# A change to a kernel

A Trainium2 kernel in raw Bass for eight cores. Each change is traced through the code before it is run; then its result is given, and at the end why.

## The inputs

From the reference program:

~~~python
D_MODEL = 1024
BATCH = 1
SEQ = 512
DEPTH = 1
N_META = 16
N_HEADS = 16
N_KV_HEADS = 4
HEAD_DIM = 64
Q_GROUP = N_HEADS // N_KV_HEADS
WINDOW = 128
BLOCK = 128
SSM_WIDTH = D_MODEL // 2
SSM_GROUP_CH = 16
SSM_GROUPS = SSM_WIDTH // SSM_GROUP_CH
SSM_STATE = 64
N_DIR = 2
DT_MIN = 1e-3
DT_MAX = 1e-1
D_FF = 2816
EPS = 1e-6
NEG = -1e30
ATTN_Q = N_HEADS * HEAD_DIM
ATTN_KV = N_KV_HEADS * HEAD_DIM
SPLITS = [ATTN_Q, ATTN_Q + ATTN_KV, ATTN_Q + 2 * ATTN_KV,
          ATTN_Q + 2 * ATTN_KV + SSM_WIDTH,
          ATTN_Q + 2 * ATTN_KV + SSM_WIDTH + D_MODEL]
IN_COLS = ATTN_Q + 2 * ATTN_KV + SSM_WIDTH + 2 * D_MODEL
kernel_name = "hybrid_s5_swa_macaron_encoder"
~~~

The reference program's inputs, by name, type and shape, before any split over the cores:

~~~text
x: float32 [1, 512, 1024]
meta_tokens: float32 [16, 1024]
ffn1_norm: float32 [1, 1024]
ffn1_w_gate: float32 [1, 1024, 2816]
ffn1_w_up: float32 [1, 1024, 2816]
ffn1_w_down: float32 [1, 2816, 1024]
mix_norm: float32 [1, 1024]
w_in: float32 [1, 1024, 4096]
ssm_lam_re: float32 [1, 2, 32, 64]
ssm_lam_im: float32 [1, 2, 32, 64]
ssm_log_dt: float32 [1, 2, 32]
ssm_b_re: float32 [1, 2, 32, 64, 16]
ssm_b_im: float32 [1, 2, 32, 64, 16]
ssm_c_re: float32 [1, 2, 32, 16, 64]
ssm_c_im: float32 [1, 2, 32, 16, 64]
ssm_d: float32 [1, 512]
ssm_w_glu: float32 [1, 512, 512]
attn_sink: float32 [1, 16]
w_branch_ssm: float32 [1, 512, 1024]
w_branch_attn: float32 [1, 1024, 1024]
w_out: float32 [1, 1024, 1024]
ffn2_norm: float32 [1, 1024]
ffn2_w_gate: float32 [1, 1024, 2816]
ffn2_w_up: float32 [1, 1024, 2816]
ffn2_w_down: float32 [1, 2816, 1024]
final_norm: float32 [1024]
~~~

## The kernel

This version passes the check below. Parts that the changes do not touch are left out, as marked.

~~~python
import math
from contextlib import ExitStack
import numpy as np
import concourse.bass as bass
from concourse import mybir
F32 = mybir.dt.float32
F32R = mybir.dt.float32r
ALU = mybir.AluOpType
ACT = mybir.ActivationFunctionType
AX = mybir.AxisListType
CORES = 8
P = 128
# ... lines 13 to 15 left out
T = META + SEQ
# ... lines 17 to 25 left out
HALVES = [slice(0, KD // 2), slice(KD // 2, KD)]
# ... lines 27 to 33 left out
GROUPS, STATE, CH = 32, 64, 16
SSM = GROUPS * CH
KS = SSM // P
GB = P // CH
CHUNK = 8
NCH = T // CHUNK
OCH = OWN // CHUNK
# ... lines 41 to 82 left out
LAGS = 2 * CHUNK - 1
# ... lines 84 to 89 left out
MADE = [*range(1, KS), 0]
# ... lines 91 to 107 left out
    slot, before, last = [], [], {}
# ... lines 109 to 113 left out
        before.append(last.get(n, OPENED[n] if n in (S_HI, S_HI + 1, S_X) else None))
# ... lines 115 to 133 left out
def build(nc, tokens, key_distance, ssm_mask, ffn1_norm, ffn1_w_gate, ffn1_w_up, ffn1_w_down, mix_norm, w_in,
# ... lines 135 to 137 left out
    with ExitStack() as ctx:
        def sb(name, shape, dt=F32, stack=ctx):
            return stack.enter_context(nc.sbuf_tensor(name, shape, dt))
# ... lines 141 to 163 left out
        k_odd = probs_area[:, 0:LAGS * 4 * CH].rearrange("p (l q c) -> p l q c", l=LAGS, q=4)
# ... lines 165 to 175 left out
        own_group = sb("own_group", [P, GB, CH])
# ... lines 177 to 200 left out
        kern = sb("kern", [P, 2, GB, CHUNK, CH], stack=made)
        with ExitStack() as s1:
# ... lines 203 to 206 left out
            lags = sb("lags", [P, KS, LAGS, CH], stack=s1)
            cT = sb("cT", [P, KS, 2, P], stack=s1)
            cpw = sb("cpw", [P, 2, GROUPS, CHUNK], stack=s1)
            t1 = sb("t1", [P, 2, T], stack=s1)
            t2 = sb("t2", [P, 2, T], stack=s1)
            bb = sb("bb", [P, 3, GB, CH], stack=s1)
            bb_pair = sb("bb_pair", [P, 2, GB, 2, CH], stack=s1)
# ... lines 214 to 220 left out
        bpw = prm[:, 0:2 * CHUNK].rearrange("p r g -> p (r g)").rearrange("p (q g k) -> p q g k", q=2, g=GROUPS)
        bpw_made = tmp[:].rearrange("p q k -> p (q k)")[:, 0:2 * GROUPS * CHUNK]
# ... lines 223 to 226 left out
        with ExitStack() as s2:
            w1b = [w1[:]]
            W = kern[:].rearrange("p q g s c -> p (q g s c)").rearrange("p (n g t k) -> p n g t k", n=4, g=GB, t=CHUNK)
            scan_tmp = sb("scan_tmp", [P, 4, GB, NCH], stack=s2)
            ta, tb = scan_tmp[:, 0:2], scan_tmp[:, 2:4]
            uT = scan_tmp[:].rearrange("p q g k -> p (q g k)").rearrange("p (b s k) -> p b s k", b=KS, s=CHUNK)
            U = sb("U", [P, GROUPS, NCH], stack=s2)
            w1b.append(sb("w1b", [P, 2, GB, P], stack=s2)[:])
            q_area = sb("q_area", [P, LAGS * 4 * CH + 9 * GB // 2 * CH], stack=s2)
            ev_q = q_area[:, 0:2 * 512].rearrange("p (b n) -> p b n", b=2)
            k_even = q_area[:, 0:LAGS * 4 * CH].rearrange("p (l q c) -> p l q c", l=LAGS, q=4)
            c_pair = q_area[:, LAGS * 4 * CH:].rearrange("p (n j q c) -> p n j q c", n=3, j=GB // 2, q=3)
            uo = sb("uo", [P, KS, CHUNK, OCH], stack=s2)
# ... lines 240 to 278 left out
        u_dram = nc.dram_tensor("u_regroup", [KS, GB, CH, CHUNK, NCH], F32, kind="Internal").ap()
# ... lines 280 to 296 left out
        u_mm, u_ready, k_mm, k_ready, v_ready = (sem(n) for n in ("u_mm", "u_ready", "k_mm", "k_ready", "v_ready"))
        u_out, u_in = ([sem(f"{n}{i}") for i in (0, 1)] for n in ("u_out", "u_in"))
# ... lines 299 to 314 left out
        F, B = slice(0, STATE), slice(STATE, P)
        def tile(t):
            return slice(t * P, min((t + 1) * P, T))
# ... lines 318 to 372 left out
        def _(sp):
# ... lines 374 to 397 left out
            for half in (0, 1):
                cols = slice(half * D // 2, (half + 1) * D // 2)
# ... lines 400 to 455 left out
        def _(pool):
# ... lines 457 to 494 left out
            step(pool.affine_select(out=own_group[:], in_=own_group[:], compare_op=ALU.is_ge, fill=0.0, base=0,
                                    pattern=[[-CH, GB], [0, CH]], channel_multiplier=1))
            step(pool.affine_select(out=own_group[:], in_=own_group[:], compare_op=ALU.is_ge, fill=0.0, base=CH - 1,
                                    pattern=[[CH, GB], [0, CH]], channel_multiplier=-1))
# ... lines 499 to 544 left out
            ts(tn(M0), tn(A_), 0.35, ALU.is_le)
            ts(tn(M1), tn(A_), -0.35, ALU.is_ge)
            tt(tn(M0), tn(M0), tn(M1), ALU.mult)
            ts(tn(M1), tn(M0), -1.0, ALU.mult, 1.0, ALU.add)
            pool.wait_ge(act_small_done, 2)
            ts(tn(EXPA), tn(EXPA), 1.0, ALU.subtract)
            tt(tn(EXPA), tn(EXPA), tn(M1), ALU.mult)
            tt(tn(E1), tn(E1), tn(M0), ALU.mult)
            tt(tn(E1), tn(E1), tn(EXPA), ALU.add)
            tt(tn(COSM1), tn(SINH), tn(SINH), ALU.mult)
            ts(tn(COSM1), tn(COSM1), -2.0, ALU.mult)
            ts(tn(COS), tn(COSM1), 1.0, ALU.add)
            ts(tn(ER), tn(E1), 1.0, ALU.add)
            tt(tn(LBR), tn(ER), tn(COS), ALU.mult)
            tt(tn(LBI), tn(ER), tn(SINR), ALU.mult)
            tt(tn(X_), tn(E1), tn(COS), ALU.mult)
            tt(tn(X_), tn(X_), tn(COSM1), ALU.add)
            tt(tn(DEN), tn(LR), tn(LR), ALU.mult)
            tt(tn(M0), tn(LI), tn(LI), ALU.mult)
            tt(tn(DEN), tn(DEN), tn(M0), ALU.add)
            tt(tn(CR), tn(X_), tn(LR), ALU.mult)
            tt(tn(M0), tn(LBI), tn(LI), ALU.mult)
            tt(tn(CR), tn(CR), tn(M0), ALU.add)
            tt(tn(CI), tn(LBI), tn(LR), ALU.mult)
            tt(tn(M0), tn(X_), tn(LI), ALU.mult)
            tt(tn(CI), tn(CI), tn(M0), ALU.subtract)
            tt(tn(R8), tn(ER), tn(ER), ALU.mult)
            tt(tn(R8), tn(R8), tn(R8), ALU.mult)
            tt(tn(R8), tn(R8), tn(R8), ALU.mult)
            powers(PW, tn(LBR), tn(LBI))
            u1, u2, tmp2 = [tn(COS), tn(SINR)], [tn(X_), tn(U2I)], [tn(M0), tn(M1)]
            cmul(u2, u1, u1, tmp2)
            cmul(u1, u2, u2, tmp2)
            cmul(u2, u1, u1, tmp2)
            powers(UB, u2[0], u2[1])
            powers(UA, tn(UB + 8), tn(UB + 17))
            pool.sem_inc(powers_ready, 1)
            for i in range(KS):
                if i + 1 < KS:
                    pool.wait_ge(ct_mm, i + 1)
                    pool.wait_ge(bb_ready, i + 1)
                    state_params(i + 1)
                pool.wait_ge(phase_ready, i + 1)
                pool.dma_start(phase_dram[MADE[i]], sums[:]).then_inc(phase_kept, 16)
                if i < KS - 1:
                    pool.wait_ge(w1_ev, 2 * i + 2)
                    pool.dma_start(w1_dram[MADE[i]], w1_row).then_inc(w1_kept, 16)
            def spread_decay(i):
                par = i % 2
                after(pool, sx_ready, i - 1)
                step(pool.tensor_copy(decay[:, par],
                                      prm[:, R8, i * GB:(i + 1) * GB].unsqueeze(2).to_broadcast([P, GB, NCH])))
                pool.memset(decay[:, par, :, 0:1], 0.0).then_inc(decay_ready, 1)
            def input_kernel_in(i):
                after(pool, sin_mm, 2 * i - 2)
                pool.dma_start(w1b[i % 2].rearrange("p q g n -> p (q g n)"), w1_dram[i]).then_inc(w1_in[i % 2], 16)
            def phases_in(i):
                after(pool, sx_ready, i - 1)
                pool.dma_start(eb[:, i % 2].rearrange("p q g k -> p (q g k)"), phase_dram[i]).then_inc(phase_in[i % 2], 16)
            def lag_blocks(i):
                after(pool, y_mm, i - 1)
                pool.tensor_tensor((k_even, k_odd)[i % 2],
                                   lags[:, MADE.index(i)].unsqueeze(2).to_broadcast([P, LAGS, 4, CH]),
                                   group_pick[:].unsqueeze(1).unsqueeze(3).to_broadcast([P, LAGS, 4, CH]), ALU.mult)
            def pair_c(i):
                after(pool, y_mm, i)
                for n in (0, 1):
                    pool.tensor_copy(c_pair[:, n, :, 0::2, :],
                                     cT[:, MADE.index(i), n].rearrange("p (j q c) -> p j q c", j=GB // 2, q=2))
                pool.tensor_scalar(c_pair[:, 2, :, 0::2, :],
                                   cT[:, MADE.index(i), 1].rearrange("p (j q c) -> p j q c", j=GB // 2, q=2),
                                   -1.0, None, ALU.mult).then_inc(c_paired, 1)
            token_rstd(1)
            pool.wait_ge(chunk_done, C_U)
            all_kept(pool)
            phases_in(0)
            input_kernel_in(1)
            phases_in(1)
            spread_decay(0)
            spread_decay(1)
# ... lines 625 to 630 stand in the diff
            lag_blocks(0)
            pair_c(0)
            input_kernel_in(3)
            phases_in(2)
            spread_decay(2)
            pool.wait_ge(chunk_done, C_V + 1)
            lag_blocks(1)
            phases_in(3)
            spread_decay(3)
            pair_c(1)
            lag_blocks(2)
            pair_c(2)
            lag_blocks(3)
            pair_c(3)
            for s in own:
                pool.wait_ge(s["var_ready"], 1)
                pool.tensor_tensor(rstd_o[:], var_o[:], expo[:], ALU.pow).then_inc(s["rstd_ready"], 1)
        @block.tensor
        def _(pe):
            def chunk_ready(c):
                if in_parts(c):
                    pe.wait_ge(w_hi, part_of(c) + 2)
                    pe.wait_ge(w_lo, part_of(c) + 2)
                else:
                    pe.wait_ge(w_loaded[SLOT[c]], LOAD * FILLS[c])
            def half_of(k):
                return slice(k % 2 * OWN, (k % 2 + 1) * OWN)
            def stand(bank, c, t0, nk, x_hi, x_lo, ready=None, from_k=0, beside=None, every=1):
                for k in range(nk):
                    if ready is not None:
                        pe.wait_ge(ready, from_k + k + 1)
                    cols = slice((t0 + every * k) * P, (t0 + every * k + 1) * P)
                    for n, (w, xt) in enumerate(((hi(c), x_hi), (hi(c), x_lo), (left(c), x_hi))):
                        for a in (0, 1):
                            ins = pe.matmul(PS[:, bank + a, 0:HALF], w[:, cols],
                                            xt[:, k, a * HALF:(a + 1) * HALF],
                                            start=k == 0 and n == 0, stop=k == nk - 1 and n == 2)
                        if beside is not None and 3 * k + n < 3 * nk - 1:
                            beside(3 * k + n)
                return ins
            def stream(bank, c, x, nk, first, last):
                for k in range(nk):
                    ins = pe.matmul(PS[half_of(k), bank, :], x(k), raw(c)[:, k * 512:(k + 1) * 512],
                                    start=first and k < 2, stop=last and k >= nk - 2)
                return ins
            def wide(banks, c, x, k0, width=D, to=0):
                for n, bank in enumerate(banks):
                    cols = slice(n * 512, min((n + 1) * 512, width))
                    o = to if cols.stop - cols.start < 512 else 0
                    for k in (0, 1):
                        ins = pe.matmul(PS[half_of(k), bank, o:o + cols.stop - cols.start], x(2 * k0 + k),
                                        raw(c)[:, k * width + cols.start:k * width + cols.stop], start=k0 == 0, stop=k0 == 3)
                return ins
            def turn(b):
                pe.wait_ge(ev_ready, b + 1)
                for j in range(4):
                    o = TR_COL[b] + j * OWN
                    for h in (0, 1):
                        cols = slice((2 * j + h) * OWN, (2 * j + h + 1) * OWN)
                        ins = pe.matmul(PS[half_of(h), TR_BANK[b], o:o + OWN], (ev_q if b < B_GATE else ev)[:, b % 2, cols], fold[:], start=True, stop=True)
                ins.then_inc(tr_mm, 1)
            def sum_squares(n):
                s = norms[n]
                pe.wait_ge(s["sum_ready"], KD + 1)
                for t in range(FULL + 1):
                    cols = tile(t)
                    ins = pe.matmul(PS[0:cols.stop - cols.start, ssq_bank(n), t:t + 1], ssum[:, cols], ones[:, 0:1],
                                    start=True, stop=True)
                ins.then_inc(s["ssq_mm"], 1)
            def spread_rstd(n):
                s = norms[n]
                pe.wait_ge(s["diag_ready"], 1)
                for t in range(FULL):
                    pe.matmul(PS[:, 6, tile(t)], ones[:], diag[:, t, :], start=True, stop=True)
                pe.matmul(PS[:, 7, 0:REST], ones[0:REST, :], diag[0:REST, FULL, 0:REST], start=True, stop=True
                          ).then_inc(s["bcast_mm"], 1)
            def ssm_evacuated(c):
                for i, stage in ssm_slots(c):
                    if stage == 0:
                        pe.wait_ge(ct_ev, i + 1)
# ... lines 711 to 730 left out
            def ssm_lags(c, h):
                banks = ssm_banks(c)
                for i, stage in ssm_slots(c):
# ... lines 734 to 737 left out
                    for ri in (0, 1):
                        for j in range(GB // 2):
                            for dr, part in enumerate((B, F)):
                                pe.matmul(PS[2 * CH * j:2 * CH * (j + 1), banks[dr], 0:P],
# ... lines 742 to 845 left out
            def value_tile(t):
                bank, o = value_at(t)
                back = slice(T - WINDOW, T)
# ... lines 849 to 866 left out
            def ssm_input(i):
                par = i % 2
                after(pe, w1_in[par], 16 * ((i + 1) // 2))
                pe.wait_ge(u_in[i // 2], 16 * CHUNK)
                after(pe, sin_ev, 6 * i)
                for ri, bank in ((0, 6), (1, 0)):
                    for g in range(GB):
                        for part in (F, B):
                            ins = pe.matmul(PS[part, bank + g // 4, (g % 4) * NCH:(g % 4 + 1) * NCH],
                                            w1b[par][:, ri, g, part], U[:, i * GB + g, :], start=True, stop=True)
                    ins.then_inc(sin_mm, 1)
            def ssm_output(i):
# ... lines 879 to 882 left out
                for lag in (0, *range(1 - CHUNK, 0), *range(1, CHUNK)):
                    n, t0, s0 = CHUNK - abs(lag), max(lag, 0), max(-lag, 0)
                    for h in (0, 1):
                        part = slice(h * OWN, (h + 1) * OWN)
                        pe.matmul(PS[part, 4, i * OWN + t0 * OCH:i * OWN + (t0 + n) * OCH],
                                  (k_even, k_odd)[i % 2][part, lag + CHUNK - 1].rearrange("p q c -> p (q c)"),
                                  uo[part, i, s0:s0 + n, :].rearrange("p s k -> p (s k)"), start=lag == 0, stop=False)
                pe.wait_ge(ahead_ready, i + 1)
                for m in (0, 1):
                    for n, c in enumerate((0, 0, 1, 2)):
                        for j in range(GB // 2):
                            ins = pe.matmul(PS[2 * CH * j:2 * CH * (j + 1), 4, i * OWN:(i + 1) * OWN],
# ... lines 895 to 898 left out
            def scores(t):
# ... lines 900 to 903 left out
                for n in range(3):
                    for b in (0, 1):
                        part = slice(b * DH, (b + 1) * DH)
# ... lines 907 to 916 left out
            def values(t):
# ... lines 918 to 921 left out
                dims = slice((2 * a + b) * DH, (2 * a + b + 1) * DH)
                for j in range(KTILES):
                    for r in (0, 1):
                        own = slice(r * OWN, (r + 1) * OWN)
# ... lines 926 to 1068 left out
        def _(act):
# ... lines 1070 to 1098 left out
            def ssm_kernels(c, stages):
                banks = ssm_banks(c)
                for i, stage in ssm_slots(c):
# ... lines 1102 to 1113 left out
                    if stage == 6:
# ... lines 1115 to 1117 left out
                        for dr, dst, src in ((0, 0, CH), (1, 8 * CH, 0)):
                            act.activation(lags[:, i].rearrange("p l c -> p (l c)")[:, dst:dst + 7 * CH], PS[:, banks[dr], src:src + 7 * CH], ACT.Copy
                                           ).then_inc(krow_ev, 1)
            def late_constants():
                with nc.allow_non_contiguous_dma("gains and parameters, a few KB"):
                    for n, g in enumerate((mix_norm[0], ffn2_norm[0], final_norm)):
                        act.dma_start(gains[:, n + 1, :], g.rearrange("(k p) -> p k", p=P)).then_inc(const_loaded, 16)
                    act.wait_ge(consts_made, 1)
                    act.dma_start(dskip[:], ssm_d[0].rearrange("(b p) -> p b", p=P)).then_inc(const_loaded, 16)
                    for b in (0, 1):
                        act.dma_start(negsink[b * OWN:(b + 1) * OWN, :],
                                      attn_sink.rearrange("o (t b) -> b o t", b=2)[b].to_broadcast([OWN, TILES])
                                      ).then_inc(const_loaded, 16)
                act.dma_start(mask[:], ssm_mask).then_inc(const_loaded, 16)
            def up_step(f):
                c, b = c_up(f), f % 2
                if f > 1:
                    split_hi(c + 1)
                if f == 0:
                    act.wait_ge(lam_tr, 1)
                    act.activation(prm[:, LR:LI + 1].rearrange("p q g -> p (q g)"), PS[:, 5, 0:2 * GROUPS], ACT.Copy)
                    act.activation(tn(DT), PS[:, 5, 2 * GROUPS:3 * GROUPS], ACT.Exp).then_inc(act_small_done, 1)
                    late_constants()
                    split_hi(c + 2)
                    rstd_out(0)
                ssm_kernels(c, (0,))
                act.wait_ge(gate_scaled, f + 1)
                act.activation(t1[:, b], t1[:, b], ACT.Silu).then_inc(silu_done, 1)
                ssm_kernels(c, (4, 6))
                act.wait_ge(gg_ready, f + 1)
                if f == FH:
                    act.wait_ge(chunk_done, c_down(0, KD - 1) + 1)
                act.activation(gh[:, f % FH, :], t2[:, b], ACT.Copy).then_inc(gh_ready, 1)
            def down_step(half, m):
                c = c_down(half, m)
                split_hi(c + 1)
                ssm_kernels(c, (0, 4, 6))
                if half == 1:
                    norm_hi(1, m, down_added, KD + m + 1)
                    norm_square(1, m)
            with nc.allow_non_contiguous_dma("gains and parameters, a few KB"):
                act.dma_start(gains[:, 0, :], ffn1_norm[0].rearrange("(k p) -> p k", p=P)).then_inc(gain_loaded, 16)
                for q, lam in enumerate((ssm_lam_re, ssm_lam_im)):
                    act.dma_start(lam_raw[:, q], lam[0].rearrange("d g p -> g d p")).then_inc(lam_loaded, 16)
                act.dma_start(dt_raw, ssm_log_dt[0].rearrange("d g -> g d")).then_inc(lam_loaded, 16)
            act.wait_ge(consts_made, 1)
            act.activation(first_copy[:], expo[:], ACT.Copy)
            act.wait_ge(gain_loaded, 16)
            for k in range(KD):
                if k == KD - 1:
                    act.wait_ge(w_loaded[SLOT[0]], LOAD)
                    act.activation(hi(0)[:, KD * P:CW], raw(0)[:, KD * P:CW], ACT.Copy).then_inc(w_hi, 1)
                if k % 2:
                    act.wait_ge(x_tr, k + 1)
                    act.wait_ge(x_even, k // 4 * 2 + 1)
                    act.activation(hT[:, k, 0:FULL * P], PS[:, x_bank(k), :], ACT.Copy).then_inc(x_odd, 1)
                    norm_hi(0, k, x_odd, k // 2 + 1)
                else:
                    norm_hi(0, k, x_even, k // 2 + 1)
                if k == 3:
                    act.wait_ge(half_loaded, 16)
                    act.activation(hi(0)[:, 0:KD * P], raw(0)[:, 0:KD * P], ACT.Copy).then_inc(w_hi, 1)
                    norm_square(0, 0)
                    norm_square(0, 1)
                if k == 5:
                    norm_square(0, 2)
            norm_square(0, 3)
            split_hi(1)
            for k in range(KD // 2, KD):
                norm_square(0, k)
            for half in (0, 1):
                for f in range(half * FH, (half + 1) * FH):
                    up_step(f)
                    if f == 1:
                        act.wait_ge(const_loaded, 112)
                        act.wait_ge(act_small, 1)
                        act.activation(tn(EXPA), tn(A_), ACT.Exp)
                        act.activation(tn(SINH), tn(RH), ACT.Sin)
                        act.activation(tn(SINR), tn(R_), ACT.Sin).then_inc(act_small_done, 1)
                for m in range(KD):
                    down_step(half, m)
            def regroup_out(i):
# ... lines 1200 to 1217 stand in the diff
            all_kept(act)
# ... lines 1219 to 1225 stand in the diff
                    act.wait_ge(sin_mm, 2 * i + ri + 1)
                    def src(part):
                        return PS[part, bank:bank + 2, 0:4 * NCH].rearrange("p a (g k) -> p a g k", g=4)
                    def dst(part, cols):
                        return sin_[part, i % 2, ri, :, cols].rearrange("p (a g) k -> p a g k", a=2)
                    act.activation(dst(F, slice(0, NCH - OCH)), src(F)[:, :, :, OCH:NCH], ACT.Copy).then_inc(sin_ev, 1)
                    act.activation(dst(F, slice(NCH - OCH, NCH)), src(F)[:, :, :, 0:OCH], ACT.Copy).then_inc(sin_ev, 1)
                    act.activation(dst(B, slice(None, None, -1)), src(B), ACT.Copy).then_inc(sin_ev, 1)
            def queries(a):
                act.wait_ge(tr_mm, a + 1)
                act.activation(qT[:, a].rearrange("p r n -> p (r n)"), PS[:, TR_BANK[a], 0:QG * OWN], ACT.Copy,
                               scale=DH ** -0.5).then_inc(q_ready, 1)
            def gates_out(n):
                act.wait_ge(tr_mm, B_GATE + n + 1)
                act.activation(gsig[:, 4 * n:4 * (n + 1), :].rearrange("p m n -> p (m n)"),
                               PS[:, TR_BANK[B_GATE + n], 0:4 * OWN], ACT.Copy).then_inc(gates_ev, 1)
            def y_out():
                act.wait_ge(y_mm, KS)
                act.activation(y1, PS[:, 4, 0:KS * OWN], ACT.Copy).then_inc(y_ev, 1)
            def exps(t):
                act.wait_ge(negm_ready, t + 1)
                row = sc[:, t % 3, :]
                act.activation(row, row, ACT.Exp, bias=negm[:, t:t + 1], accum_out=rs[:, t:t + 1])
                act.activation(sk[:, t:t + 1], sk[:, t:t + 1], ACT.Exp).then_inc(exp_done, 1)
            def values_out():
                act.wait_ge(rk_mm, 1)
                act.wait_ge(chunk_done, C_V + 1)
                act.activation(rcol[:, FULL + 1:FULL + 3], PS[:, 5, 256:258], ACT.Copy).then_inc(rk_ready, 1)
                act.wait_ge(rk_ready, 1)
                for t in range(KTILES):
                    bank, o = value_at(t)
                    ins = act.activation(vt[:, t, :], PS[:, bank, o:o + KVH * DH], ACT.Copy, scale=value_rstd(t))
                ins.then_inc(v_ready, 1)
            queries(0)
            queries(1)
            state_inputs(0)
            state_inputs(1)
            values_out()
            state_inputs(2)
            evacuate(B_GATE)
            evacuate(B_GATE + 1)
            state_inputs(3)
            gates_out(0)
            gates_out(1)
            exps(0)
            y_out()
            for t in range(TILES):
                if t + 1 < TILES:
                    exps(t + 1)
                if t == 2:
                    evacuate(B_GATE + 2)
                    evacuate(B_GATE + 3)
                if t in (3, 4):
                    gates_out(t - 1)
                act.wait_ge(t_mm, t + 1)
                after(act, pv_mm, t - 1)
                act.activation(pt[:, t % 2].rearrange("p j n -> p (j n)"), PS[:, 7, 0:KEYS], ACT.Copy).then_inc(pt_act, 1)
                if t == 1:
                    act.wait_ge(gelu_arg, 1)
                    act.activation(arg[:], arg[:], ACT.Exp, scale=-GELU_SCALE).then_inc(gelu_exp, 1)
                if t == TILES - 1:
                    evacuate(B_GLU)
            act.wait_ge(pv_mm, TILES)
            act.activation(yas[:], PS[:, 4, :].rearrange("p (m n) -> p m n", m=KD), ACT.Copy).then_inc(yas_ready, 1)
            act.wait_ge(tr_mm, B_GLU + 1)
            act.activation(sig[:].rearrange("p b n -> p (b n)"), PS[:, 5, KS * OWN:2 * KS * OWN], ACT.Sigmoid).then_inc(glu_sig, 1)
            act.activation(gsig, gsig, ACT.Sigmoid).then_inc(gates_sig, 1)
            for b in (B_BA, B_BA + 1, B_BS, B_BS + 1, B_OUT, B_OUT + 1):
                evacuate(b)
            for p in range(PAIRS):
                act.wait_ge(tr_mm, gate_block(p) + 1)
                after(act, gg2, p - 1)
                gate = slice(0, 4 * OWN if p < PAIRS - 1 else 2 * OWN)
                act.activation(f1[:, p % 2, gate], PS[:, TR_BANK[gate_block(p)], gate], ACT.Silu).then_inc(silu2, 1)
            for n in (0, 1):
                evacuate(B_DOWN2 + n)
        @block.vector
        def _(ve):
            link = Chain(ve, dve_chain)
            def as_f32(ap):
# ... lines 1306 to 1347 left out
            big = [P, GB // 2, CHUNK, CH]
            def table(k):
                return [prm[:, k + 9 * q:k + 9 * q + 9] for q in (0, 1)]
            def ssm_setup():
# ... lines 1352 to 1359 left out
                for q in (0, 1):
                    for dst, part, order in ((cpw, F, slice(1, 9)), (cpw, B, slice(8, 0, -1)),
                                             (by_state, F, slice(7, None, -1)), (by_state, B, slice(0, 8))):
# ... lines 1363 to 1365 left out
            halves = [slice(h * GB // 2, (h + 1) * GB // 2) for h in (0, 1)]
            t4 = [tmp[:, q, 0:GB * P // 2].rearrange("p (g s c) -> p g s c", g=GB // 2, s=CHUNK) for q in (0, 1)]
            def b_bar(i):
                gs = slice(MADE[i] * GB, (MADE[i] + 1) * GB)
                ve.wait_ge(ssm_in, i * 128 + 128)
                after(ve, lag_mm, i)
                coef = [prm[:, k, gs].unsqueeze(2).to_broadcast([P, GB, CH]) for k in (CR, CI)]
# ... lines 1373 to 1379 left out
            def own_lag0(i):
# ... lines 1381 to 1385 left out
                ve.tensor_reduce(lags[:, i, CHUNK - 1, :], own.rearrange("p (g c) -> p c g", g=GB), AX.X, ALU.add
                                 ).then_inc(lag0_ready, 1)
                ve.wait_ge(lag0_ready, i + 1)
            def phases(i):
                gs = slice(MADE[i] * GB, (MADE[i] + 1) * GB)
# ... lines 1391 to 1393 left out
                cmul([phase[:, q].rearrange("p g (j l) -> p g j l", l=8) for q in (0, 1)],
                     [ua[q][:, :, gs].rearrange("p j g -> p g j").unsqueeze(3).to_broadcast(es) for q in (0, 1)],
                     [ub[q][:, 0:8, gs].rearrange("p l g -> p g l").unsqueeze(2).to_broadcast(es) for q in (0, 1)],
# ... lines 1397 to 1401 left out
            def groups(i, h):
                return slice(MADE[i] * GB + halves[h].start, MADE[i] * GB + halves[h].stop)
# ... lines 1404 to 1471 left out
                                        ).then_inc(down_added, 1)
                if half == 1:
                    norm_step(1, m)
                ssm_late(c)
            norm_start(0)
            ve.memset(var[:], 1.0)
            for k in range(KD):
                if k % 2 == 0:
                    ve.wait_ge(x_tr, k + 1)
                    if k % (KD // 2) == 0:
                        kk = slice(k, k + KD // 2)
                        ve.tensor_copy(hT[:, kk, FULL * P:T],
                                       PS[:, 0, k * REST:(k + KD // 2) * REST].rearrange("p (k n) -> p k n", n=REST))
                    ve.tensor_copy(hT[:, k, 0:FULL * P], PS[:, x_bank(k), :]).then_inc(x_even, 1)
                if k == 0:
                    ve.wait_ge(gain_loaded, 16)
                if k:
                    norm_step(0, k - 1)
                if k == 4:
                    ve.wait_ge(w_hi, 1)
                    ve.tensor_tensor(left(0)[:, 0:KD * P], raw(0)[:, 0:KD * P], as_f32(hi(0)[:, 0:KD * P]), ALU.subtract
                                     ).then_inc(w_lo, 1)
            norm_step(0, KD - 1)
            ve.wait_ge(w_hi, 2)
            ve.tensor_tensor(left(0)[:, KD * P:CW], raw(0)[:, KD * P:CW], as_f32(hi(0)[:, KD * P:CW]), ALU.subtract
                             ).then_inc(w_lo, 1)
            for half in (0, 1):
                for f in range(half * FH, (half + 1) * FH):
                    up_step(f)
                if half == 1:
                    ve.wait_ge(phase_kept, 16 * KS)
                    norm_start(1)
                for m in range(KD):
                    down_step(half, m)
            ve.tensor_copy(h_own[:], hT[:, :, 0:OWN])
            split_lo(C_U + 1)
            token_var(1)
            token_diag(1)
            ve.wait_ge(norms[1]["rstd_ready"], 1)
            ve.wait_ge(norms[1]["xh_ready"], KD)
            all_kept(ve)
            def u_tile(bt):
                for h in (0, 1):
                    ins = ve.tensor_tensor(
                        uT[:, bt, :, h * (NCH // 2):(h + 1) * (NCH // 2)].rearrange("p s k -> p k s"),
                        PS[:, 2 * bt + h, 0:HALF].rearrange("p (k s) -> p k s", s=CHUNK),
                        rstd_b[:, h * HALF:(h + 1) * HALF].rearrange("p (k s) -> p k s", s=CHUNK), ALU.mult)
                ins.then_inc(u_ready, 1)
            tt(xo[:], h_own[:], rstd_b[:, 0:OWN].unsqueeze(1).to_broadcast([P, KD, OWN]), ALU.mult)
            ve.tensor_tensor(xo[:], xo[:], gains[:, 1, :].unsqueeze(2).to_broadcast([P, KD, OWN]), ALU.mult
                             ).then_inc(xo_ready, 1)
            ve.wait_ge(u_mm, 1)
            u_tile(0)
            ve.wait_ge(chunk_done, C_U + 1)
            u_tile(1)
            split_lo(C_K)
            for dst, src in zip(xk, (xh, xl)):
                ve.tensor_copy(dst[:, :, 0:OWN], src[:, :, P:AHEAD])
                blocks = src[:, :, AHEAD:AHEAD + BLOCKS * OWN].rearrange("p k (b n) -> p k b n", n=OWN)[:, :, :, 0:META]
                ve.tensor_copy(dst[:, :, OWN:P].rearrange("p k (b n) -> p k b n", n=META), blocks)
            ve.tensor_copy(rk[:, 0:OWN], rstd_b[0:1, P:AHEAD])
            ve.tensor_copy(rk[:, OWN:P].rearrange("p (b n) -> p b n", n=META), key_pieces(rstd_b[0:1])[1]
                           ).then_inc(xk_ready, 1)
            ve.wait_ge(u_mm, 2)
            u_tile(2)
            ve.wait_ge(chunk_done, C_U + 2)
            u_tile(3)
            split_lo(C_V)
            def key_half(a):
                if a:
                    ve.wait_ge(chunk_done, C_K + 1)
                else:
                    ve.wait_ge(k_mm, 1)
                ve.tensor_tensor(in_halves(kT[:, a]), pair_of(2 * a), in_halves(rstd_b[:]), ALU.mult
                                 ).then_inc(k_ready, 1)
            key_half(0)
            def scan(i):
                par = i % 2
                ve.wait_ge(sin_ev, 6 * (i + 1))
                ve.wait_ge(phase_in[par], 16 * (i // 2 + 1))
# ... lines 1552 to 1557 stand in the diff
                for q, t in ((0, ta), (1, tb)):
                    link(ve.tensor_tensor_scan(states[:, q].rearrange("p g k -> p (g k)"),
                                               decay[:, par].rearrange("p g k -> p (g k)"),
                                               t[:, 0].rearrange("p g k -> p (g k)"), 0.0, ALU.mult, ALU.add))
                used = slice(NCH - OCH - 1, NCH - 1)
                for q, r, n, m in ((0, 0, 0, 0), (1, 1, 0, 1), (0, 1, 1, 0), (1, 0, 1, 1)):
                    ins = ve.tensor_tensor(tu[:, n, m], e[q][:, :, used], states[:, r, :, used], ALU.mult)
                link(ins)
                for part, src in ((F, slice(0, OCH)), (B, slice(None, None, -1))):
                    ve.tensor_tensor(sx[part, par, 0], tu[part, 0, 0, :, src], tu[part, 0, 1, :, src], ALU.subtract)
                    ins = ve.scalar_tensor_tensor(out=sx[part, par, 1], in0=tu[part, 1, 0, :, src], scalar=-1.0,
                                                  in1=tu[part, 1, 1, :, src], op0=ALU.mult, op1=ALU.subtract)
                ins.then_inc(sx_ready, 1)
            def states_ahead(i):
                par = i % 2
                ve.wait_ge(sx_ready, i + 1)
                if i == 0:
                    ve.wait_ge(chunk_done, C_V + 1)
                after(ve, y_mm, i)
                power = [cpw[:, q, i * GB:(i + 1) * GB].unsqueeze(3).to_broadcast([P, GB, CHUNK, OCH]) for q in (0, 1)]
                state = [sx[:, par, r].unsqueeze(2).to_broadcast([P, GB, CHUNK, OCH]) for r in (0, 1)]
                for n, (q, r) in enumerate(((0, 0), (1, 1), (0, 1), (1, 0))):
                    ins = ve.tensor_tensor(W[:, n], power[q], state[r], ALU.mult)
                ins.then_inc(ahead_ready, 1)
            scan(0)
            key_half(1)
            for i in range(1, KS):
                scan(i)
                states_ahead(i - 1)
            states_ahead(KS - 1)
            ve.wait_ge(dist_in, 96)
            link(ve.tensor_scalar(negsink[:], negsink[:], -1.0, None, ALU.mult))
            def maxima(t):
                ve.wait_ge(s_mm, 2 + t // 4 * 4 + t % 2 * 2)
                after(ve, t_mm, t - 2)
                link(ve.scalar_tensor_tensor(out=sc[:, t % 3], in0=dist, scalar=negslope[:, t:t + 1],
                                             in1=PS[:, score_bank(t), 0:KEYS], op0=ALU.mult, op1=ALU.add))
                ve.sem_inc(biased, 1)
                link(ve.tensor_reduce(mx[:, t:t + 1], sc[:, t % 3], AX.X, ALU.max))
                link(ve.scalar_tensor_tensor(out=negm[:, t:t + 1], in0=mx[:, t:t + 1], scalar=-1.0,
                                             in1=negsink[:, t:t + 1], op0=ALU.mult, op1=ALU.min))
                ve.tensor_tensor(sk[:, t:t + 1], negm[:, t:t + 1], negsink[:, t:t + 1], ALU.subtract
                                 ).then_inc(negm_ready, 1)
            def normalised(t):
                ve.wait_ge(exp_done, t + 1)
                tt(den[:, t:t + 1], rs[:, t:t + 1], sk[:, t:t + 1], ALU.add)
                link(ve.reciprocal(den[:, t:t + 1], den[:, t:t + 1]))
                ve.tensor_scalar(sc[:, t % 3], sc[:, t % 3], den[:, t:t + 1], None, ALU.mult).then_inc(p_ready, 1)
            def by_time(t):
                return t.rearrange("p b (k t) -> p b t k", t=CHUNK)
            maxima(0)
            maxima(1)
            for t in range(TILES):
                normalised(t)
                if t + 2 < TILES:
                    maxima(t + 2)
                if t == 1:
                    ve.wait_ge(y_ev, 1)
                    tt(arg[:], y1, y1, ALU.mult)
                    link(ve.scalar_tensor_tensor(out=arg[:], in0=arg[:], scalar=1.0 / GELU_CUBIC, in1=y1, op0=ALU.add,
                                                 op1=ALU.mult))
                    ve.tensor_scalar(arg[:], arg[:], -EXP_RANGE / GELU_SCALE, None, ALU.max).then_inc(gelu_arg, 1)
                if t == 2:
                    ve.wait_ge(gelu_exp, 1)
                    ts(arg[:], arg[:], 1.0, ALU.add)
                    link(ve.reciprocal(arg[:], arg[:]))
                    ve.tensor_tensor(z[:], y1, arg[:], ALU.mult).then_inc(z_ready, 1)
            ve.wait_ge(glu_sig, 1)
            ve.tensor_tensor(by_time(ysf[:]), z[:].rearrange("p (b t k) -> p b t k", b=KS, t=CHUNK), sig[:].rearrange("p b (t k) -> p b t k", t=CHUNK), ALU.mult
                             ).then_inc(ysf_ready, 1)
            for h in (0, 1):
                ve.wait_ge(tr_mm, B_BS + h + 1)
                ve.wait_ge(gates_sig, 1)
                link(ve.tensor_tensor(mg[:, h], gsig.rearrange("p (b m) n -> p b m n", b=2)[:, :, HALVES[h], :],
                                      PS[:, 6 + h, :].rearrange("p (b m n) -> p b m n", b=2, m=KD // 2), ALU.mult))
                ve.tensor_tensor(mg[:, h, 0], mg[:, h, 0], mg[:, h, 1], ALU.add).then_inc(mg_ready, 1)
            def own_gained(n, part):
                return ve.tensor_tensor(xn[:, part], h_own[:, part],
                                        gains[:, n + 2, part].unsqueeze(2).to_broadcast([P, part.stop - part.start, OWN]),
                                        ALU.mult)
# ... lines 1638 to 1649 left out
            def gate_up(p):
                n = 4 if p < PAIRS - 1 else 2
                up = slice(0, 4 * OWN) if p < PAIRS - 1 else slice(2 * OWN, 4 * OWN)
# ... lines 1653 to 1691 left out
def scan_mask(core):
    first = META + OWN * core
    later = first + CHUNK * np.arange(OCH, NCH) < T
    rows = np.ones((2, NCH), np.float32)
    rows[0, 0:NCH - OCH] = ~later
    rows[1, 0:NCH - OCH] = later[::-1]
# ... lines 1698 to 1706 left out
    for core in range(CORES):
# ... lines 1708 to 1719 left out
~~~

## The check

Each version is built for the chip and then run in the instruction-level simulator with its race detector on. The run must end, and the outputs must be finite and agree with the reference within bounds. A version can fail by a data race, a semaphore race, a deadlock, NaN or inf, wrong values, a read of memory that it has not written, or a refusal by the build. The simulator fills memory that was never written with NaN and refuses most reads of bytes that still belong to an earlier tile.

## Change 1, to the kernel above

~~~diff
--- before.py
+++ after.py
@@ -625,6 +625,10 @@
             step(pool.tensor_tensor(group_pick[:], own_group[:, 0:4, 0], own_group[:, 4:8, 0], ALU.add))
             pool.wait_ge(u_ready, KS)
             pool.tensor_copy(uo[:], uT[:, :, :, 0:OCH]).then_inc(uo_ready, 1)
+            pool.wait_ge(u_out[1], 32)
+            for s in range(CHUNK):
+                pool.dma_start(U[s * CH:(s + 1) * CH, 2 * GB:4 * GB, :],
+                               u_dram.rearrange("b g c s k -> s c (b g) k")[s][:, 2 * GB:4 * GB, :]).then_inc(u_in[1], 16)
             input_kernel_in(2)
             pool.wait_ge(tr_mm, B_Q + 2)
             step(pool.memset(c_pair, 0.0))
@@ -1200,18 +1204,18 @@
                 act.wait_ge(u_ready, i + 1)
                 act.dma_start(u_dram[i].rearrange("g c s k -> (g c) (s k)"),
                               uT[:, i].rearrange("p s k -> p (s k)")).then_inc(u_out[i // 2], 16)
-            def regroup_in(later):
-                gs = slice(later * 2 * GB, (later + 1) * 2 * GB)
-                act.wait_ge(u_out[later], 32)
+            def regroup_in():
+                gs = slice(0, 2 * GB)
+                act.wait_ge(u_out[0], 32)
                 for s in range(CHUNK):
                     act.dma_start(U[s * CH:(s + 1) * CH, gs, :],
-                                  u_dram.rearrange("b g c s k -> s c (b g) k")[s][:, gs, :]).then_inc(u_in[later], 16)
+                                  u_dram.rearrange("b g c s k -> s c (b g) k")[s][:, gs, :]).then_inc(u_in[0], 16)
             split_hi(C_U + 1)
             rstd_out(1)
             regroup_out(0)
             split_hi(C_K)
             regroup_out(1)
-            regroup_in(0)
+            regroup_in()
             regroup_out(2)
             split_hi(C_V)
             regroup_out(3)
@@ -1219,7 +1223,6 @@
             act.wait_ge(xo_ready, 1)
             evacuate(B_Q)
             evacuate(B_Q + 1)
-            regroup_in(1)
             def state_inputs(i):
                 after(act, sx_ready, i - 1)
                 for ri, bank in ((0, 6), (1, 0)):
@@ -1552,6 +1555,7 @@
                 ve.wait_ge(decay_ready, i + 1)
                 if i == 0:
                     ve.wait_ge(uo_ready, 1)
+                    ve.wait_ge(u_out[1], 32)
                 e = [eb[:, par, q, :, 0:NCH] for q in (0, 1)]
                 states = sin_[:, par]
                 cmul([ta[:, 0], tb[:, 0]], e, [states[:, 0], states[:, 1]], [ta[:, 1], tb[:, 1]], conj=True)
~~~

### Trace

1. Hunks in order.
   - Pool queue: after the `uo` copy come a wait `u_out[1] >= 32` and eight DMAs into `U[s*16:(s+1)*16, 16:32, :]`, each adding 16 to `u_in[1]`.
   - Activation queue: `regroup_in` loses its argument and keeps only groups 0 to 15, `u_out[0]` and `u_in[0]`.
   - Its one remaining call stands where `regroup_in(0)` stood.
   - The call `regroup_in(1)` after `evacuate(B_Q + 1)` is gone.
   - Vector `scan(0)`: an added `ve.wait_ge(u_out[1], 32)`.

2. Shapes. GB = 8, CH = 16, CHUNK = 8, and T = 16 + 512 = 528 gives NCH = 66. `2 * GB:4 * GB` is 16:32, which equals the old `gs` for `later = 1`.
   - For s = 0 the destination is partitions 0:16, groups 16:32, 66 words. For s = 3 it is partitions 48:64, and for s = 7 partitions 112:128.
   - The source `[s][:, 16:32, :]` is [16, 16, 66], with b = 2 and 3 only. In `U` (32 groups) and `u_dram` (4*8 groups) the index 32 is an exclusive end, so nothing runs out of bounds.

3. Operand legality on the Pool queue. The DMA goes DRAM to SBUF, fp32 to fp32, with no transpose, and the last dim is a contiguous run of 264 bytes. The destination takes its partitions from dim 0 only. The Trainium skill's DMA page limits transpose to the hardware path, while plain copies may be issued from GpSimd.
   - Does the descriptor count overflow the carveout? Each DMA has 16*16 = 256 runs, eight make 2048, and at 16 bytes each that is 32 KiB per ring side. The carveout gives each ring 16 partitions of 16 KiB, 256 KiB. It fits.

4. Is the DRAM data there? `regroup_out(i)` increments `u_out[i // 2]` by 16, so i = 2 and i = 3 bring `u_out[1]` to 32. Both must have landed in full, because 32 is the sum of both complete increments. The Pool's `wait_ge(u_out[1], 32)` therefore covers b = 2 and 3, exactly the blocks read. The wait is on the queue that issues the loads.

5. Semaphore values. `u_in[1]` receives 8 * 16 = 128, now only from Pool DMAs. The tensor engine's `pe.wait_ge(u_in[i // 2], 16 * CHUNK)` asks for 128, the total, for i = 2 and 3. `u_in[0]` likewise gets 128 from the activation queue. `u_out[1]` has two waiters, both at its final 32, and no printed line clears it. No partial sum can satisfy a wait.

6. The removed block took one wait with it: activation no longer waits for `u_out[1]`. What rested on that? `uT` is a view of `scan_tmp`, as are `ta` and `tb`. The stores of `regroup_out(2)` and `(3)` read `uT[:, 2]` and `uT[:, 3]`.
   - `scan(0)` writes those bytes through `cmul`. Before the change, `sin_ev >= 6` implied that activation had passed the `u_out[1]` wait. Now `sin_ev` says only that the stores were issued.
   - The new vector wait stands before `cmul`, and vector instructions follow it in program order, so the stores have finished reading before the first overwrite. Blocks 0 and 1 are still covered: activation waits for `u_out[0] >= 32` before the evacuations that raise `sin_ev`. The Pool's own read of `uT` is closed by `ve.wait_ge(uo_ready, 1)`.
   - Later scans follow on the same queue.

7. Does any other writer touch `scan_tmp`? The printed lines show only `u_tile` and `scan`. Every `u_tile` precedes `scan(0)` on the vector queue and also precedes the store of its block through `u_ready`. Nothing else loses its order.

8. Are the bytes of `U[:, 16:32]` free earlier than before? `U` is in `s2`, which may take over bytes of `s1`. The old load came after `all_kept(act)` and two evacuations.
   - The Pool has already run `pool.wait_ge(chunk_done, C_U)`, `all_kept(pool)` and `wait_ge(u_ready, KS)`. `u_ready` follows `all_kept(ve)` and `u_mm`, so vector and tensor work of the earlier phase is behind it. `u_out[1]` adds that activation had issued everything up to `regroup_out(3)`, which includes the last use of `t1`, `t2` and the kernel evacuations.
   - Between `regroup_out(3)` and the old call, activation ran only `all_kept`, the `xo_ready` wait and evacuations into `ev_q`, a part of `q_area`. That is a separate tensor from `U`. `lags`, `cT` and `cpw` stay in use after either position, so the earlier date changes nothing for them. The bodies of `all_kept` and the addresses are left out. The same tensor's first half is already loaded earlier, with `u_ready` at 2 or more.

9. Deadlock. Pool at the new wait needs activation through `regroup_out(3)`, which needs `u_ready >= 4` and `split_hi(C_V)`. `u_ready` 4 comes from `u_tile(3)`, behind `chunk_done` `C_U + 2`. Could either need a later Pool item?
   - The Pool's next item is `input_kernel_in(2)`, which waits for `sin_mm >= 2`, hence for `ssm_input(0)`. So the later items already stood behind tensor work needing `u_in[0]`. Before `regroup_out(3)` activation's printed calls name only `u_ready`, `u_out[0]`, weight splits and `rstd_out(1)`, whose Pool partner `token_rstd(1)` is earlier.
   - The body of `split_hi` is left out.

10. The other direction: `ssm_input(2)` needs `u_in[1]`, issued before `input_kernel_in(2)` on the same queue, and that DMA is itself needed for `w1_in[0]`. The new loads wait for nothing that `ssm_input(2)` produces. The vector wait in `scan(0)` comes after `sin_ev >= 6`, at which point activation has issued both stores, so it always ends.

11. Neighbours on Pool. The `uo` copy reads `uT` and writes `uo`; the new DMAs read DRAM and write `U`, with no shared bytes, so a DMA starting before the copy completes is harmless. `input_kernel_in(2)` writes `w1b[0]`, another tensor. The DMAs write different partitions of `U`, and the first half goes to groups 0:16, so no two overlap.

12. Weighing. The riskiest new access pair is `scan(0)` writing `ta`/`tb` over `uT` while the last two stores may still read it; `ve.wait_ge(u_out[1], 32)` closes it. The read of `u_dram` on a new queue is closed by the Pool's own wait, and the reads of `U` by the 128 count. The forecast is that the version passes, with a small remainder for the hidden bodies.

Verdict before the run: it passes the check (chance of passing: 88 in 100).

### Result

The version passed the check.

## Why change 1 passed

A near version failed with a data race:

~~~text
RaceCondition: Single-core race (core 0)
WRITE(scan_tmp) without proper synchronization with prior op READ(scan_tmp) that updates u_out1 to 16, but this WRITE only waited on u_out1 >= 0. The prior op is SDMA packets on HWDGE queue of Activation (qActDynamicHW) engines 0,1,2,3,4,5,6,7,8,9,10,11,12,13,14,15 (#21 on engine 0).
Prior Instruction I-6273 : ACT DMACopy wait:S[u_ready]>=3 out=[dt.float32@u_regroup_set+135168:[[528, 128], [1, 528]]] in=[dt.float32@scan_tmp_set+1056:[[2112, 128], [1, 528]]] queue=qActDynamicHW mode=Copy oob_is_err=True cce_op=AluOpType.bypass single_packet=False ant_dge_precooked=True  update:S[u_out1]+=16
[cut]
~~~

From that version to this one:

~~~diff
--- before.py
+++ after.py
@@ -1556,4 +1556,5 @@
                 if i == 0:
                     ve.wait_ge(uo_ready, 1)
+                    ve.wait_ge(u_out[1], 32)
                 e = [eb[:, par, q, :, 0:NCH] for q in (0, 1)]
                 states = sin_[:, par]
~~~

The most exposed place is the vector write to `ta`/`tb` in `scan(0)`. These are views of `scan_tmp`, and so is `uT`, which the stores of `regroup_out(2)` and `regroup_out(3)` read.

Formerly the activation queue passed `act.wait_ge(u_out[1], 32)` inside `regroup_in(1)` before `state_inputs(0)`. The vector's `ve.wait_ge(sin_ev, 6 * (i + 1))` therefore carried the stores' completion. The change removes that call. Activation can then raise `sin_ev` with the stores only issued.

The Pool's new wait does not help the vector engine: it stands after the `uo` copy that raises `uo_ready`. `ssm_input(0)` needs only `u_in[0]`.

The near version differs only by lacking `ve.wait_ge(u_out[1], 32)`. Its message names a WRITE to `scan_tmp` that "only waited on u_out1 >= 0" against the activation DMACopy with `wait:S[u_ready]>=3`, reading at +1056. That is 2 * 528, block 2, so it is `regroup_out(2)`. The printed part of the message does not name the writing instruction; the added line's place makes the `cmul` in `scan(0)` the likely one.

With the line, 32 is the full sum of both stores, so both have finished reading. The rule comes from the skill's DMA page: only the full increment shows completion. The new loads are ordered by the Pool's own wait for 32, and their reader by `16 * CHUNK` = 128. Behaviour on a chip: not run.

The trace in hindsight. The forecast was right. Step 6 decided it: it found that the removed block took the `u_out[1]` wait with it, that `sin_ev` then shows the stores only as issued, and that the vector's wait for 32 comes before `cmul`. The near version's race confirms that hazard. Recounted: 16 * 16 = 256 runs per load, 2048 for eight, 8 * 16 = 128 on `u_in[1]`, 16 + 16 = 32 on `u_out[1]`. Steps 8 and 9 rested partly on left-out lines: the bodies of `all_kept`, `split_hi` and the evacuations, and the addresses of `U`. The pass settles the doubts about earlier reuse of those bytes and about deadlock for the simulator only.

To carry over. When a DMA reload moves to another engine's queue, list the engines that relied on the old queue's wait through a later semaphore. Check that each one overwriting the earlier DMAs' source still waits for their full completion count.
